# A change to a kernel

A Trainium2 kernel in raw Bass. Each change is traced through the code before it is run; then its result is given, and at the end why.

## The inputs

From the reference program:

~~~python
D_MODEL = 1024
BATCH = 1
SEQ = 1024
DEPTH = 2
DEC_BATCH = 1
DEC_SEQ = 1024
PAST_LEN = 128
N_MIXERS = 2
HEAD_DIM = 64
N_HEADS_A = 16
DILATIONS = ((128, 1), (512, 4), (2048, 16))
N_DIL = len(DILATIONS)
DIL_BLOCK_Q = 64
N_BUCKETS = 32
T5_MAX_DISTANCE = 1024
N_HEADS_B = 16
GRID_W = 64
NA_KH = 8
NA_KW = 16
NA_COL_BLOCK = 16
NA_KEY_COLS = NA_COL_BLOCK + NA_KW
N_GROUPS = 4
EXPERTS_PER_GROUP = 8
N_EXPERTS = N_GROUPS * EXPERTS_PER_GROUP
TOP_K = 2
D_EXPERT = 512
ALPHA = (2 * DEPTH) ** 0.25
BETA = (8 * DEPTH) ** -0.25
N_A_LAYERS = (DEPTH + 1) // 2
N_B_LAYERS = DEPTH // 2
LN_EPS = 1e-5
NEG_INF = -1e30
kernel_name = "hybrid_dilated_neighbourhood_hmoe_encoder"
_drawn_inputs = setup_inputs
def setup_inputs(seed: int = 0) -> dict:
    key = jax.random.key(seed)
    ks = jax.random.split(key, 17)
    f32 = jnp.float32
    def nrm(k, shape, scale):
        return jax.random.normal(k, shape, f32) * scale
    da = N_HEADS_A * HEAD_DIM
    db = N_HEADS_B * HEAD_DIM
    return {
        "x_prompt": nrm(ks[0], (BATCH, SEQ, D_MODEL), 1.0),
        "x_sample": nrm(ks[1], (DEC_BATCH, DEC_SEQ, D_MODEL), 1.0),
        "t5_table": nrm(ks[2], (N_BUCKETS, N_HEADS_A), 0.5),
        "w_qkv_a": nrm(ks[3], (N_A_LAYERS, D_MODEL, N_DIL * 3 * da), D_MODEL ** -0.5),
        "w_o_a": nrm(ks[4], (N_A_LAYERS, da, D_MODEL), BETA * da ** -0.5),
        "w_qkv_b": nrm(ks[5], (N_B_LAYERS, D_MODEL, 3 * db), D_MODEL ** -0.5),
        "w_o_b": nrm(ks[6], (N_B_LAYERS, db, D_MODEL), BETA * db ** -0.5),
        "rpb_b": nrm(ks[7], (N_B_LAYERS, N_HEADS_B, 2 * NA_KH - 1, 2 * NA_KW - 1), 0.5),
        "ln_g": 1.0 + nrm(ks[8], (DEPTH, 2, D_MODEL), 0.02),
        "ln_b": nrm(ks[9], (DEPTH, 2, D_MODEL), 0.02),
        "w_rg": nrm(ks[10], (DEPTH, D_MODEL, N_GROUPS), D_MODEL ** -0.5),
        "b_rg": nrm(ks[11], (DEPTH, N_GROUPS), 0.01),
        "w_re": nrm(ks[12], (DEPTH, D_MODEL, N_EXPERTS), D_MODEL ** -0.5),
        "b_re": nrm(ks[13], (DEPTH, N_EXPERTS), 0.01),
        "w1": nrm(ks[14], (DEPTH, N_EXPERTS, D_MODEL, D_EXPERT), D_MODEL ** -0.5),
        "w3": nrm(ks[15], (DEPTH, N_EXPERTS, D_MODEL, D_EXPERT), D_MODEL ** -0.5),
        "w2": nrm(ks[16], (DEPTH, N_EXPERTS, D_EXPERT, D_MODEL), BETA * D_EXPERT ** -0.5),
    }
def setup_inputs(seed=0):
    import zlib
    import numpy as np
    out = dict(_drawn_inputs(seed))
    spreads = {}
    factors = {'t5_table': 2.685, 'b_rg': 7.175, 'b_re': 6.652}
    for name, (base, spread) in spreads.items():
        noise = np.random.default_rng([zlib.crc32(name.encode()), seed]).standard_normal(out[name].shape)
        drawn = base * np.exp(spread * noise) if base else spread * noise
        out[name] = __import__('jax').numpy.asarray(drawn.astype(out[name].dtype))
    for name, factor in factors.items():
        out[name] = (out[name] * factor).astype(out[name].dtype)
    return out
~~~

## The kernel

This version passes the check below. Parts that the changes do not touch are left out, as marked.

~~~python
from contextlib import ExitStack, contextmanager
import math
import numpy as np
import concourse.bass as bass
from concourse import mybir
F32 = mybir.dt.float32
F32R = mybir.dt.float32r
BF16 = mybir.dt.bfloat16
I32 = mybir.dt.int32
U32 = mybir.dt.uint32
ALU = mybir.AluOpType
ACT = mybir.ActivationFunctionType
AX = mybir.AxisListType
P = 128
D = 1024
KC = D // P
# ... lines 17 to 19 left out
TILES = TOKENS // P
SEQ_TILES = SEQ // P
HALF = 512
HEADS = 16
HD = 64
PAIRS = HEADS // 2
# ... lines 26 to 35 left out
N_GROUPS = 4
# ... lines 37 to 41 left out
ALPHA = (2 * DEPTH) ** 0.25
# ... lines 43 to 84 left out
    cols = (kc[None] >= start[:, None]) & (kc[None] < start[:, None] + NA_KW)
    edge = np.where(cols, 0.0, NEG).astype(np.float32)
    t = np.arange(IN_TN) + IN_T0
    rows = (t[None] >= row[:, None] - NA_KH // 2) & (t[None] < row[:, None] + NA_KH // 2)
# ... lines 89 to 93 left out
        lo = min(max(2 * i - NA_KH // 2, 0), GRID_H - NA_KH)
        hi = min(max(2 * i + 1 - NA_KH // 2, 0), GRID_H - NA_KH) + NA_KH
# ... lines 96 to 122 left out
        self.x1 = dram("x1", (TOKENS, D))
# ... lines 124 to 129 left out
    def sem(name):
        taken.append(nc.alloc_semaphore(f"{tag}_{name}"))
        return taken[-1]
# ... lines 133 to 135 left out
def project_qkv(nc, tag, x, w, ident, classes, qT, kT, v, clear=(), bias=None):
    with ExitStack() as ctx:
        def sb(name, shape, dt=F32):
            return ctx.enter_context(nc.sbuf_tensor(f"{tag}_{name}", shape, dt))
        sem = ctx.enter_context(phase_semaphores(nc, tag))
        n_g = len(classes)
# ... lines 142 to 144 left out
        W_PARTS = 4
        WK = KC // W_PARTS
# ... lines 147 to 151 left out
        w_raw = sb("w_raw", [P, 2, KC, HALF])
# ... lines 153 to 155 left out
        ps_x = ctx.enter_context(nc.psum_tensor(f"{tag}_ps_x", [P, 2, 4, P], F32))
        ps_out = ctx.enter_context(nc.psum_tensor(f"{tag}_ps_out", [P, BANKS, HALF], F32))
        x_loaded = [sem(f"x_loaded{i}") for i in range(X_BUFS)]
        w_loaded = [sem(f"w_loaded{i}") for i in range(2)]
# ... lines 160 to 257 left out
                def load_x(i):
                    if i >= X_BUFS:
                        sp.wait_ge(x_turned, 2 * (i - X_BUFS) + 2)
                    sp.dma_start(x_rows[:, i % X_BUFS, :], x[bass.ts(i, P), :]).then_inc(x_loaded[i % X_BUFS], 16)
# ... lines 262 to 285 left out
                def turn(i):
                    pe.wait_ge(x_loaded[i % X_BUFS], 16 * (i // X_BUFS + 1))
                    for h in range(2):
                        if i >= 1:
                            pe.wait_ge(x_lo_done, 2 * (i - 1) + h + 1)
                        for k in range(4):
                            done = pe.transpose(ps_x[:, h, k, :], x_rows[:, i % X_BUFS, bass.ts(4 * h + k, P)],
                                                ident[:])
                        done.then_inc(x_turned, 1)
# ... lines 295 to 417 left out
        self.rows = ctx.enter_context(nc.sbuf_tensor("bias_rows_sb", [HEADS, N_ROW], F32))
        self.scratch, self.rpb, self.c_edge, self.c_inner = scratch, rpb, c_edge, c_inner
def bias_rows(nc, t5_table, c_bucket, rows):
    with ExitStack() as ctx:
        sem = ctx.enter_context(phase_semaphores(nc, "br"))
        table = ctx.enter_context(nc.sbuf_tensor("br_table", [N_BUCKETS + 1, HEADS], F32))
        select = ctx.enter_context(nc.sbuf_tensor("br_select", [N_BUCKETS + 1, N_ROW], F32))
        ps = ctx.enter_context(nc.psum_tensor("br_ps", [P, N_DIL, REL_ROW], F32))
# ... lines 426 to 445 left out
def dilated_attention(nc, ident, scratch):
# ... lines 447 to 462 left out
    with ExitStack() as ctx:
        def sb(name, shape, dt=F32):
            return ctx.enter_context(nc.sbuf_tensor(f"da_{name}", shape, dt))
        sem = ctx.enter_context(phase_semaphores(nc, "da"))
# ... lines 467 to 473 left out
        rows = sb("rows", [P, 2, JOBS, OROW])
        ps_s = ctx.enter_context(nc.psum_tensor("da_ps_s", [P, 4, 2, KEYS], F32))
        ps_t = ctx.enter_context(nc.psum_tensor("da_ps_t", [P, 2, 4, P], F32))
        ps_o = ctx.enter_context(nc.psum_tensor("da_ps_o", [P, 2, HALF], F32))
        padded = sem("padded")
# ... lines 479 to 482 left out
        exped = sem("exped")
# ... lines 484 to 486 left out
        stepped = sem("stepped")
# ... lines 488 to 492 left out
        with nc.Block() as block:
# ... lines 494 to 549 left out
            def _(pe):
                def scores(j):
# ... lines 552 to 557 left out
                    for head in range(2):
                        done = pe.matmul(ps_s[:, j % 4, head, 0:job["nk"]],
# ... lines 560 to 562 left out
                def transposes(j):
# ... lines 564 to 568 left out
                    for head in range(2):
                        for c in range(nc_):
                            done = pe.transpose(ps_t[:, j % 2, head * nc_ + c, :],
                                                prob[:, j % 2, head, bass.ts(c, P)], ident[:])
                    done.then_inc(turned, 1)
                def outputs(j):
# ... lines 575 to 579 left out
                    for head in range(2):
                        for c in range(nc_):
                            done = pe.matmul(ps_o[:, j % 2, bass.ts(head, V_COLS)], probT[:, j % 2, head * nc_ + c, :],
# ... lines 583 to 595 left out
            def _(dve):
                dve.memset(q_one[0:HD, :, :, 1, :], 0.0).then_inc(q_zeroed, 1)
                dve.memset(q_one[HD:P, :, :, 0, :], 0.0).then_inc(q_zeroed, 1)
                def add_bias(j):
# ... lines 600 to 606 left out
                    if j >= 3:
                        dve.wait_ge(exped, 2 * (j - 3) + 2)
                    dve.sem_inc(stepped, 1)
                    nk, col = job["nk"], job["bias"]
                    for head in range(2):
                        dve.tensor_tensor_reduce(
                            minus_s[:, j % 3, head, 0:nk], ps_s[:, j % 4, head, 0:nk],
                            bias[:, s, head, col:col + nk], -1.0, BIG, ALU.add, ALU.min,
                            rows[:, s, n, LOW + head:LOW + head + 1]).then_inc(biased, 1)
                def place(j):
# ... lines 617 to 619 left out
                    dve.tensor_copy(rows[:, u % 2, n, 0:LOW].rearrange("p (h x) -> p h x", h=2), own
# ... lines 621 to 628 left out
            def _(act):
                def store(u, g):
                    act.wait_ge(placed, u * JOBS + (g + 1) * SEQ_TILES)
                    for dst, src in out_rows(u, g):
                        act.dma_start(dst, src).then_inc(stored[u % 2], 16)
                def exps(j):
                    u, n, job = work[j]
                    for head in range(2):
# ... lines 637 to 639 left out
                        act.activation(prob[:, j % 2, head, 0:job["nk"]], minus_s[:, j % 3, head, 0:job["nk"]],
                                       ACT.Exp, bias=rows[:, u % 2, n, LOW + head:LOW + head + 1], scale=-1.0
                                       ).then_inc(exped, 1)
                def copy(j):
                    u, n, job = work[j]
                    act.wait_ge(turned, j + 1)
                    if j >= 2:
                        act.wait_ge(summed, j - 1)
                    m = 2 * job["nk"] // P
                    act.activation(probT[:, j % 2, 0:m, :], ps_t[:, j % 2, 0:m, :], ACT.Copy
                                   ).then_inc(turned_sb, 1)
                for j in range(ALL):
                    exps(j)
                    if j >= 1:
                        copy(j - 1)
                    if j >= SEQ_TILES + 5 and (j - 5) % SEQ_TILES == 0:
                        store(*divmod((j - 5) // SEQ_TILES - 1, N_DIL))
                copy(ALL - 1)
# ... lines 658 to 695 stand in the diff
        br = sb("br", [P, N_LOGITS])
        gain_sb = sb("gain", [P, D])
        shift_sb = sb("shift", [P, D])
# ... lines 699 to 711 stand in the diff
        stats = sb("stats", [P, 2, 6])
# ... lines 713 to 967 stand in the diff
            return ctx.enter_context(nc.sbuf_tensor(f"{tag}_{name}", shape, dt))
        self.logits = sb("logits", [P, TILES, N_GROUPS + N_EXPERTS])
        self.gates = sb("gates", [P, TILES, TOP_K])
        self.slots = sb("slots", [P, TILES, TOP_K], U32)
        self.table = sb("table", [1, 6, BLOCKS + 1], I32)
        (self.PACK, self.TOTAL, self.SIDE, self.FETCH, self.AHEAD, self.AFTER) = range(6)
def route_tokens(nc, tag, routing, c_iota, c_before, scratch):
    with ExitStack() as ctx:
        def sb(name, shape, dt=F32):
            return ctx.enter_context(nc.sbuf_tensor(f"{tag}_{name}", shape, dt))
        sem = ctx.enter_context(phase_semaphores(nc, tag))
        T, G, E, B = TILES, N_GROUPS, N_EXPERTS, BLOCKS + 1
        RING = 4
        iota = sb("iota", [P, B])
        before = sb("before", [P, P])
        ones = sb("ones", [P, P])
        rows = sb("rows", [P, RING, D])
        one = {n: sb(n, [P, T]) for n in ("g_max", "g_sum", "g_prob", "g_at", "max1", "at1", "max2", "at2", "gap",
                                          "gap_exp", "both", "share", "slot1", "slot2")}
        g_shift, g_exp, g_rank, g_one = (sb(n, [P, T, G]) for n in ("g_shift", "g_exp", "g_rank", "g_one"))
        masked, rank, one1, one2, both, base, picked = (sb(n, [P, T, E]) for n in (
            "masked", "rank", "one1", "one2", "chosen", "base", "picked"))
        totals, resets, running = (sb(n, [P, E, T]) for n in ("totals", "resets", "running"))
        steps = sb("steps", [P, MAX_BLOCKS_OF_ONE])
# ... lines 992 to 994 left out
        expert, change, used, new, count, side, fetch, ahead, after, none, pack = (sb(n, [1, B]) for n in (
            "expert", "change", "used", "new", "count", "side", "fetch", "ahead", "after", "none", "pack"))
        ps_before = ctx.enter_context(nc.psum_tensor(f"{tag}_ps_before", [P, T, E], F32))
        ps_total = ctx.enter_context(nc.psum_tensor(f"{tag}_ps_total", [P, T, E], F32))
        const_loaded = sem("const_loaded")
        chain = sem("chain")
        shifted = sem("shifted")
        exped = sem("exped")
# ... lines 1003 to 1007 left out
        logits, gates = routing.logits, routing.gates
# ... lines 1009 to 1014 left out
        with nc.Block() as block:
            @block.sync
            def _(sp):
                sp.dma_start(iota[:], c_iota).then_inc(const_loaded, 16)
                sp.dma_start(before[:], c_before).then_inc(const_loaded, 16)
# ... lines 1020 to 1025 left out
            def _(pool):
                pool.wait_ge(placed, 1)
                for t in range(TILES):
                    pool.wait_ge(rows_loaded[t % RING], 16 * (t // RING + 1))
                    for k in range(TOP_K):
                        pool.indirect_dma_start(
                            out=scratch.xs, out_offset=bass.IndirectOffsetOnAxis(
                                ap=routing.slots[:, t, k:k + 1], axis=0),
                            in_=rows[:, t % RING, :], in_offset=None).then_inc(scattered[t % RING], 16)
                for i in range(RING):
                    pool.wait_ge(scattered[i], 16 * TOP_K * (TILES // RING))
            @block.tensor
            def _(pe):
                pe.wait_ge(const_loaded, 32)
# ... lines 1040 to 1082 left out
                dve.tensor_tensor(o["gap"], o["max2"], o["max1"], ALU.subtract).then_inc(shifted, 1)
# ... lines 1084 to 1134 left out
def experts(nc, tag, routing, w1, w3, w2, ident, scratch):
    with ExitStack() as ctx:
        def sb(name, shape, dt=F32):
            return ctx.enter_context(nc.sbuf_tensor(f"{tag}_{name}", shape, dt))
        def ps(name, shape):
            return ctx.enter_context(nc.psum_tensor(f"{tag}_{name}", shape, F32))
        sem = ctx.enter_context(phase_semaphores(nc, tag))
        FC = D_EXPERT // P
# ... lines 1143 to 1156 left out
        ps_x = ps("ps_x", [P, 2, 4, P])
        ps_gate = ps("ps_gate", [P, D_EXPERT])
        ps_up = ps("ps_up", [P, D_EXPERT])
        ps_h = ps("ps_h", [P, FC, P])
# ... lines 1161 to 1163 left out
        x_loaded = sem("x_loaded")
# ... lines 1165 to 1191 left out
        def over_blocks(eng, body, start=1):
# ... lines 1193 to 1201 left out
                def load_x(b):
                    sp.wait_ge(x_turned, 2 * b + 2)
                    sp.dma_start(x_row[:], scratch.xs[bass.ds(b * P, P), :]).then_inc(x_loaded, 16)
# ... lines 1205 to 1248 left out
                def turn_x(b):
                    pe.wait_ge(x_loaded, 16 * b + 16)
                    for h in range(2):
                        if not first(b):
                            pe.wait_ge(x_lo, 2 * b + h - 1)
                        for k in range(4):
                            done = pe.transpose(ps_x[:, h, k, :], x_row[:, bass.ts(4 * h + k, P)], ident[:])
                        done.then_inc(x_turned, 1)
# ... lines 1257 to 1436 left out
        def sb(name, shape, dt=F32):
            return ctx.enter_context(nc.sbuf_tensor(f"{tag}_{name}", shape, dt))
        sem = ctx.enter_context(phase_semaphores(nc, tag))
        gain_sb = sb("gain", [P, D])
        shift_sb = sb("shift", [P, D])
        x1 = sb("x1", [P, RING, D])
# ... lines 1443 to 1445 left out
        stats = sb("stats", [P, 2, 6])
        mean_var = sb("mean_var", [P, 2, 2])
        power = sb("power", [P, 1])
        guess = sb("guess", [P, 2, 1])
        check, fix, rstd = (sb(n, [P, 1]) for n in ("check", "fix", "rstd"))
        centred = sb("centred", [P, D])
        x2 = sb("x2", [P, 2, D])
        ps_r = ctx.enter_context(nc.psum_tensor(f"{tag}_ps_r", [P, SETS, 2, HALF], F32))
        const_loaded = sem("const_loaded")
        x1_loaded = [sem(f"x1_loaded{i}") for i in range(RING)]
        gathered = [sem(f"gathered{i}") for i in range(RING)]
        ready = sem("ready")
        alphas_done = sem("alphas_done")
        weighted = sem("weighted")
        summed = sem("summed")
        halves = sem("halves")
        aggregated = sem("aggregated")
        var_done = sem("var_done")
        guessed = sem("guessed")
        checked = sem("checked")
        fixed = sem("fixed")
        rooted = sem("rooted")
        gained = sem("gained")
        done_rows = sem("done_rows")
        stepped = sem("stepped")
# ... lines 1471 to 1538 left out
                def measure(t):
                    u = t % 2
                    for h in range(2):
                        dve.wait_ge(summed, 2 * t + h + 1)
                        dve.bn_stats(stats[:, h, :], ps_r[:, t % SETS, h, :]).then_inc(halves, 1)
                    dve.wait_ge(halves, 2 * t + 2)
                    dve.sem_inc(stepped, 1)
                    dve.bn_aggr(mean_var[:, u, :], stats[:]).then_inc(aggregated, 1)
                    dve.wait_ge(aggregated, t + 1)
                    dve.tensor_scalar(mean_var[:, u, 1:2], mean_var[:, u, 1:2], LN_EPS, None, ALU.add
                                      ).then_inc(var_done, 1)
# ... lines 1550 to 1582 left out
        for head in range(2):
# ... lines 1584 to 1586 left out
        def sb(name, shape, dt=F32):
            return ctx.enter_context(nc.sbuf_tensor(f"ga_{name}", shape, dt))
        sem = ctx.enter_context(phase_semaphores(nc, "ga"))
# ... lines 1590 to 1596 left out
        rows = sb("rows", [P, 2, SEQ_TILES, OROW])
        ps_s = ctx.enter_context(nc.psum_tensor("ga_ps_s", [P, 2, 2, HALF], F32))
        ps_t = ctx.enter_context(nc.psum_tensor("ga_ps_t", [P, 2, 4, P], F32))
        ps_o = ctx.enter_context(nc.psum_tensor("ga_ps_o", [P, 2, HALF], F32))
# ... lines 1601 to 1604 left out
        stepped = sem("stepped")
        exped = sem("exped")
# ... lines 1607 to 1716 left out
                def store(u):
                    hp, s = units[u]
                    act.wait_ge(placed, (u + 1) * JOBS)
                    act.dma_start(scratch.o[0, bass.ts(s, SEQ), bass.ts(hp, OROW)].rearrange(
                        "(t p) n -> p t n", p=P), rows[:, s]).then_inc(stored[s], 16)
# ... lines 1722 to 1754 left out
    scratch = Scratch(nc)
    with nc.sbuf_tensor("ident", [P, P], F32) as ident:
# ... lines 1757 to 1792 left out
~~~

## The check

Each version is built for the chip and then run in the instruction-level simulator with its race detector on. The run must end, and the outputs must be finite and agree with the reference within bounds. A version can fail by a data race, a semaphore race, a deadlock, NaN or inf, wrong values, a read of memory that it has not written, or a refusal by the build. The simulator fills memory that was never written with NaN and refuses most reads of bytes that still belong to an earlier tile.

## Change 1, to the kernel above

~~~diff
--- before.py
+++ after.py
@@ -658,38 +658,23 @@
                 store(len(units) - 1, N_DIL - 1)
                 for i in range(2):
                     act.wait_ge(stored[i], 16 * N_STORE * PAIRS)
-def staged(eng, count, steps):
-    most = max(lag for lag, _ in steps)
-    first = most + (count - most) % 2
-    def turn(n):
-        for lag, fn in steps:
-            if 0 <= n - lag < count:
-                fn(n - lag, (n - lag) % 2)
-    for n in range(first):
-        turn(n)
-    with eng.Fori(0, (count - first) // 2) as i:
-        for w in range(2):
-            for lag, fn in steps:
-                fn(2 * i + (first + w - lag), (first + w - lag) % 2)
-    for n in range(count, count + most):
-        turn(n)
-def rounds(t, u):
-    return t // 2 + 1 if isinstance(t, int) else (t - u) // 2 + 1
 def first(t):
     return isinstance(t, int) and t == 0
 def row_broadcast(row):
     return bass.AP(row.tensor, row.offset, [[0, P], [1, row.shape[-1]]])
 def merge_and_norm(nc, tag, n_g, x, w_o, gain, shift, w_rg, b_rg, w_re, b_re, ident, logits, scratch):
     N_LOGITS = N_GROUPS + N_EXPERTS
-    MIX = 5 if n_g > 1 else 1
-    NORM = 8
+    W_PARTS = 4
+    WK = KC // W_PARTS
+    H_BANKS = 3
+    AHEAD = 3
     with ExitStack() as ctx:
         def sb(name, shape, dt=F32):
             return ctx.enter_context(nc.sbuf_tensor(f"{tag}_{name}", shape, dt))
         def ps(name, shape):
             return ctx.enter_context(nc.psum_tensor(f"{tag}_{name}", shape, F32))
         sem = ctx.enter_context(phase_semaphores(nc, tag))
-        w_raw = sb("w_raw", [P, 2, D])
+        w_raw = sb("w_raw", [P, KC, D])
         wo_hi = sb("wo_hi", [P, KC, D], F32R)
         wo_lo = sb("wo_lo", [P, KC, D], F32R)
         wr = sb("wr", [P, KC, P])
@@ -699,13 +684,10 @@
         o_in = sb("o_in", [P, 2, n_g, PAIRS * OROW])
         x_in = sb("x_in", [P, 2, D])
         low = sb("low", [P, HEADS])
-        gap = sb("gap", [P, n_g, HEADS])
-        part = sb("part", [P, n_g, HEADS])
-        mass = sb("mass", [P, n_g, HEADS])
+        gap, part, mass, weight = (sb(n, [P, n_g, HEADS]) for n in ("gap", "part", "mass", "weight"))
         total = sb("total", [P, HEADS])
         inverse = sb("inverse", [P, HEADS])
-        weight = sb("weight", [P, n_g, HEADS])
-        merged = sb("merged", [P, D])
+        merged = sb("merged", [P, 2, D])
         oT_hi = sb("oT_hi", [P, 2, KC, P], F32R)
         oT_lo = sb("oT_lo", [P, 2, KC, P], F32R)
         res = sb("res", [P, D])
@@ -713,255 +695,322 @@
         mean_var = sb("mean_var", [P, 2, 2])
         power = sb("power", [P, 1])
         guess = sb("guess", [P, 2, 1])
-        check = sb("check", [P, 1])
-        fix = sb("fix", [P, 1])
-        rstd = sb("rstd", [P, 1])
+        check, fix, rstd = (sb(n, [P, 1]) for n in ("check", "fix", "rstd"))
+        centred = sb("centred", [P, D])
         x1 = sb("x1", [P, 2, D])
         x1T = sb("x1T", [P, KC, P])
         ps_o = ps("ps_o", [P, 2, 4, P])
         ps_x = ps("ps_x", [P, 2, 4, P])
-        ps_h = ps("ps_h", [P, 2, HALF])
+        ps_h = ps("ps_h", [P, H_BANKS, HALF])
         ps_l = ps("ps_l", [P, P])
-        w_loaded = [sem(f"w_loaded{i}") for i in range(2)]
-        const_loaded = sem("const_loaded")
+        w_loaded = [sem(f"w_loaded{i}") for i in range(W_PARTS)]
+        norm_loaded, route_loaded = sem("norm_loaded"), sem("route_loaded")
         o_loaded = [sem(f"o_loaded{i}") for i in range(2)]
         x_loaded = [sem(f"x_loaded{i}") for i in range(2)]
-        padded = sem("padded")
-        wo_hi_done = sem("wo_hi_done")
-        wo_lo_done = sem("wo_lo_done")
-        mix = sem("mix")
-        small = sem("small")
-        stepped = sem("stepped")
-        outer = sem("outer")
-        exped = sem("exped")
-        middle = sem("middle")
-        merges = sem("merges")
-        o_turned = sem("o_turned")
-        o_hi = sem("o_hi")
-        o_lo = sem("o_lo")
-        projected = sem("projected")
-        added = sem("added")
-        normed = sem("normed")
-        guessed = sem("guessed")
-        x1_done = sem("x1_done")
-        scaled = sem("scaled")
-        x1_turned = sem("x1_turned")
-        x1T_done = sem("x1T_done")
-        routed = sem("routed")
-        logits_done = sem("logits_done")
         x1_stored = [sem(f"x1_stored{i}") for i in range(2)]
+        (padded, ready, wo_hi_done, wo_lo_done, lowest, gapped, exped, massed, totalled, inverted, weighted, scaled,
+         middle, outer, merges, o_turned, o_hi, o_lo, projected, added, halves, stepped, aggregated, var_done, guessed,
+         checked, gained, fixed, rooted, x1_done, x1_turned, x1T_done, routed, logits_done) = (sem(n) for n in (
+             "padded", "ready", "wo_hi_done", "wo_lo_done", "lowest", "gapped", "exped", "massed", "totalled",
+             "inverted", "weighted", "scaled", "middle", "outer", "merges", "o_turned", "o_hi", "o_lo", "projected",
+             "added", "halves", "stepped", "aggregated", "var_done", "guessed", "checked", "gained", "fixed", "rooted",
+             "x1_done", "x1_turned", "x1T_done", "routed", "logits_done"))
         def heads(slot, g):
             return o_in[:, slot, g].rearrange("p (a h d) -> p a h d", a=PAIRS, h=2)[:, :, :, 0:HD]
         def stat(slot, which):
             at = (LOW, HD)[which]
             return o_in[:, slot].rearrange("p g (a n) -> p g a n", n=OROW)[:, :, :, at:at + 2]
+        def by_pair(w):
+            return w.rearrange("p (a h) -> p a h", h=2)
+        def by_branch(w):
+            return w.rearrange("p g (a h) -> p g a h", h=2)
         def spread(w):
-            return w.rearrange("p (a h) -> p a h", h=2).unsqueeze(3).to_broadcast([P, PAIRS, 2, HD])
+            return by_pair(w).unsqueeze(3).to_broadcast([P, PAIRS, 2, HD])
         with nc.Block() as block:
             @block.sync
             def _(sp):
-                sp.dma_start(gain_sb[:], row_broadcast(gain)).then_inc(const_loaded, 16)
-                sp.dma_start(shift_sb[:], row_broadcast(shift)).then_inc(const_loaded, 16)
-                sp.dma_start(br[:, 0:N_GROUPS], row_broadcast(b_rg)).then_inc(const_loaded, 16)
-                sp.dma_start(br[:, N_GROUPS:], row_broadcast(b_re)).then_inc(const_loaded, 16)
-                sp.wait_ge(padded, 1)
-                sp.dma_start(wr[:, :, 0:N_GROUPS], w_rg.rearrange("(k p) n -> p k n", p=P)).then_inc(const_loaded, 16)
-                sp.dma_start(wr[:, :, N_GROUPS:N_LOGITS], w_re.rearrange("(k p) n -> p k n", p=P)
-                             ).then_inc(const_loaded, 16)
-                for k in range(KC):
-                    if k >= 2:
-                        sp.wait_ge(wo_lo_done, k - 1)
-                    sp.dma_start(w_raw[:, k % 2, :], w_o[bass.ts(k, P), :]).then_inc(w_loaded[k % 2], 16)
-                def load(t, u):
-                    sp.wait_ge(merges, t + 1)
-                    sp.dma_start(o_in[:, u], scratch.o[0:n_g, bass.ts(t, P), :].rearrange("g p n -> p g n")
-                                 ).then_inc(o_loaded[u], 16)
-                    sp.wait_ge(added, 2 * t + 2)
-                    sp.dma_start(x_in[:, u], x[bass.ts(t, P), :]).then_inc(x_loaded[u], 16)
-                staged(sp, TILES, [(0, load)])
+                def load_o(t):
+                    if t >= 2:
+                        sp.wait_ge(merges, t - 1)
+                    sp.dma_start(o_in[:, t % 2], scratch.o[0:n_g, bass.ts(t, P), :].rearrange("g p n -> p g n")
+                                 ).then_inc(o_loaded[t % 2], 16)
+                def load_x(t):
+                    if t >= 2:
+                        sp.wait_ge(added, 2 * (t - 2) + 2)
+                    sp.dma_start(x_in[:, t % 2], x[bass.ts(t, P), :]).then_inc(x_loaded[t % 2], 16)
+                load_o(0)
+                for i in range(W_PARTS):
+                    sp.dma_start(w_raw[:, WK * i:WK * i + WK, :],
+                                 w_o[WK * i * P:WK * (i + 1) * P, :].rearrange("(k p) n -> p k n", p=P)
+                                 ).then_inc(w_loaded[i], 16)
+                load_o(1)
+                load_x(0)
+                load_x(1)
+                for t in range(2, TILES + 2):
+                    if t < TILES:
+                        load_o(t)
+                    if t >= 4:
+                        load_x(t - 2)
             @block.tensor
             def _(pe):
-                pe.sem_inc(projected, 4)
-                pe.sem_inc(x1_turned, 4)
-                pe.sem_inc(routed, 1)
-                pe.wait_ge(const_loaded, 96)
-                def turn_x(t, u):
+                def turn_o(t):
+                    pe.wait_ge(merges, t + 1)
+                    for h in range(2):
+                        if t:
+                            pe.wait_ge(o_lo, 2 * (t - 1) + h + 1)
+                        for k in range(4):
+                            done = pe.transpose(ps_o[:, h, k, :], merged[:, t % 2, bass.ts(4 * h + k, P)], ident[:])
+                        done.then_inc(o_turned, 1)
+                def project(t, h):
+                    pe.wait_ge(o_lo, 2 * t + 2)
+                    bank, cols = (2 * t + h) % H_BANKS, bass.ts(h, HALF)
+                    if 2 * t + h >= H_BANKS:
+                        pe.wait_ge(added, 2 * t + h - H_BANKS + 1)
+                    for k in range(KC):
+                        if t == 0:
+                            pe.wait_ge(wo_lo_done, k // WK + 1)
+                        parts = ((oT_hi[:, t % 2, k], wo_hi[:, k, cols]), (oT_hi[:, t % 2, k], wo_lo[:, k, cols]),
+                                 (oT_lo[:, t % 2, k], wo_hi[:, k, cols]))
+                        for m, (stationary, moving) in enumerate(parts):
+                            done = pe.matmul(ps_h[:, bank, :], stationary, moving, start=(k == 0 and m == 0),
+                                             stop=(k == KC - 1 and m == 2))
+                    done.then_inc(projected, 1)
+                def turn_x(t):
                     pe.wait_ge(x1_done, t + 1)
                     for h in range(2):
-                        pe.wait_ge(x1T_done, 2 * t + h + 1)
+                        if t:
+                            pe.wait_ge(x1T_done, 2 * (t - 1) + h + 1)
                         for k in range(4):
-                            done = pe.transpose(ps_x[:, h, k, :], x1[:, u, bass.ts(4 * h + k, P)], ident[:])
+                            done = pe.transpose(ps_x[:, h, k, :], x1[:, t % 2, bass.ts(4 * h + k, P)], ident[:])
                         done.then_inc(x1_turned, 1)
-                def turn_o(t, u):
-                    pe.wait_ge(merges, t + 3)
-                    for h in range(2):
-                        pe.wait_ge(o_lo, 2 * t + h + 1)
-                        for k in range(4):
-                            done = pe.transpose(ps_o[:, h, k, :], merged[:, bass.ts(4 * h + k, P)], ident[:])
-                        done.then_inc(o_turned, 1)
-                def project(t, u):
-                    pe.wait_ge(o_lo, 2 * t + 4)
-                    pe.wait_ge(wo_lo_done, KC)
-                    for h in range(2):
-                        pe.wait_ge(added, 2 * t + h + 3)
-                        for k in range(KC):
-                            cols = bass.ts(h, HALF)
-                            parts = ((oT_hi[:, u, k], wo_hi[:, k, cols]), (oT_hi[:, u, k], wo_lo[:, k, cols]),
-                                     (oT_lo[:, u, k], wo_hi[:, k, cols]))
-                            for m, (stationary, moving) in enumerate(parts):
-                                done = pe.matmul(ps_h[:, h, :], stationary, moving, start=(k == 0 and m == 0),
-                                                 stop=(k == KC - 1 and m == 2))
-                        done.then_inc(projected, 1)
-                def route(t, u):
-                    pe.wait_ge(x1T_done, 2 * t + 4)
-                    pe.wait_ge(logits_done, t + 1)
+                def route(t):
+                    pe.wait_ge(x1T_done, 2 * t + 2)
+                    if t == 0:
+                        pe.wait_ge(route_loaded, 64)
+                    else:
+                        pe.wait_ge(logits_done, t)
                     for k in range(KC):
                         done = pe.matmul(ps_l[:], x1T[:, k, :], wr[:, k, :], start=(k == 0), stop=(k == KC - 1))
                     done.then_inc(routed, 1)
-                staged(pe, TILES, [(2, turn_x), (0, turn_o), (0, project), (2, route)])
+                turn_o(0)
+                for t in range(TILES):
+                    project(t, 0)
+                    if t + 1 < TILES:
+                        turn_o(t + 1)
+                    if t >= 2:
+                        turn_x(t - 2)
+                    project(t, 1)
+                    if t >= 2:
+                        route(t - 2)
+                for t in range(TILES - 2, TILES):
+                    turn_x(t)
+                    route(t)
             @block.scalar
             def _(act):
-                act.sem_inc(x1T_done, 2)
-                for i in range(2):
-                    act.sem_inc(x1_stored[i], 16)
-                for k in range(KC):
-                    act.wait_ge(w_loaded[k % 2], 16 * (k // 2 + 1))
-                    act.activation(wo_hi[:, k, :], w_raw[:, k % 2, :], ACT.Copy).then_inc(wo_hi_done, 1)
-                def exp(t, u):
+                def exp(t):
                     if n_g > 1:
-                        act.wait_ge(mix, MIX * t + 2)
+                        act.wait_ge(gapped, t + 1)
                         act.activation(part[:], gap[:], ACT.Exp).then_inc(exped, 1)
-                def store(t, u):
-                    act.wait_ge(x1_done, t + 1)
-                    act.dma_start(scratch.x1[bass.ts(t, P), :], x1[:, u, :]).then_inc(x1_stored[u], 16)
-                def copy_x(t, u):
-                    for h in range(2):
-                        act.wait_ge(x1_turned, 2 * t + h + 5)
-                        act.wait_ge(routed, t + 1)
-                        act.activation(x1T[:, 4 * h:4 * h + 4, :], ps_x[:, h], ACT.Copy).then_inc(x1T_done, 1)
-                def hi(t, u):
+                def scale(t):
+                    if n_g > 1:
+                        act.wait_ge(weighted, t + 1)
+                        for g in (0, 2):
+                            for head in range(HEADS):
+                                rows = heads(t % 2, g)[:, head // 2, head % 2, :]
+                                done = act.activation(rows, rows, ACT.Copy, scale=weight[:, g, head:head + 1])
+                        done.then_inc(scaled, 1)
+                def hi(t):
                     for h in range(2):
                         act.wait_ge(o_turned, 2 * t + h + 1)
-                        act.wait_ge(projected, 2 * t + 2)
-                        act.activation(oT_hi[:, u, 4 * h:4 * h + 4, :], ps_o[:, h], ACT.Copy).then_inc(o_hi, 1)
-                staged(act, TILES, [(0, exp), (2, store), (2, copy_x), (0, hi)])
+                        if t >= 2:
+                            act.wait_ge(projected, 2 * (t - 2) + 2)
+                        act.activation(oT_hi[:, t % 2, 4 * h:4 * h + 4, :], ps_o[:, h], ACT.Copy).then_inc(o_hi, 1)
+                def copy_x(t):
+                    for h in range(2):
+                        act.wait_ge(x1_turned, 2 * t + h + 1)
+                        if t:
+                            act.wait_ge(routed, t)
+                        act.activation(x1T[:, 4 * h:4 * h + 4, :], ps_x[:, h], ACT.Copy).then_inc(x1T_done, 1)
+                def store(t):
+                    act.wait_ge(x1_done, t + 1)
+                    act.dma_start(scratch.x1[bass.ts(t, P), :], x1[:, t % 2, :]).then_inc(x1_stored[t % 2], 16)
+                act.dma_start(gain_sb[:], row_broadcast(gain)).then_inc(norm_loaded, 16)
+                act.dma_start(shift_sb[:], row_broadcast(shift)).then_inc(norm_loaded, 16)
+                act.dma_start(br[:, 0:N_GROUPS], row_broadcast(b_rg)).then_inc(route_loaded, 16)
+                act.dma_start(br[:, N_GROUPS:], row_broadcast(b_re)).then_inc(route_loaded, 16)
+                act.wait_ge(padded, 1)
+                act.dma_start(wr[:, :, 0:N_GROUPS], w_rg.rearrange("(k p) n -> p k n", p=P)).then_inc(route_loaded, 16)
+                act.dma_start(wr[:, :, N_GROUPS:N_LOGITS], w_re.rearrange("(k p) n -> p k n", p=P)
+                              ).then_inc(route_loaded, 16)
+                exp(0)
+                scale(0)
+                for i in range(W_PARTS):
+                    ks = slice(WK * i, WK * i + WK)
+                    act.wait_ge(w_loaded[i], 16)
+                    act.activation(wo_hi[:, ks, :], w_raw[:, ks, :], ACT.Copy).then_inc(wo_hi_done, 1)
+                hi(0)
+                for t in range(1, AHEAD):
+                    exp(t)
+                    scale(t)
+                for t in range(TILES):
+                    if t + AHEAD < TILES:
+                        exp(t + AHEAD)
+                        scale(t + AHEAD)
+                    if t + 1 < TILES:
+                        hi(t + 1)
+                    if t >= 2:
+                        copy_x(t - 2)
+                    if t >= 1:
+                        store(t - 1)
+                store(TILES - 1)
+                for t in range(TILES - 2, TILES):
+                    copy_x(t)
                 for i in range(2):
-                    act.wait_ge(x1_stored[i], 16 * (TILES // 2 + 1))
+                    act.wait_ge(x1_stored[i], 16 * (TILES // 2))
             @block.gpsimd
             def _(pool):
-                pool.memset(power[:], -0.5).then_inc(scaled, 1)
-                pool.wait_ge(scaled, 1)
-                pool.wait_ge(const_loaded, 96)
-                def weigh_middle(t, u):
-                    if n_g > 1:
-                        pool.wait_ge(mix, MIX * t + 5)
-                        pool.tensor_tensor(heads(u, 1), heads(u, 1), spread(weight[:, 1, :]), ALU.mult
-                                           ).then_inc(middle, 1)
-                def guess_root(t, u):
-                    pool.wait_ge(normed, NORM * t + 4)
-                    pool.tensor_tensor(guess[:, u], mean_var[:, u, 1:2], power[:], ALU.pow).then_inc(guessed, 1)
-                def affine(t, u):
-                    pool.wait_ge(normed, NORM * t + 8)
-                    pool.tensor_tensor(x1[:, u], x1[:, u], gain_sb[:], ALU.mult).then_inc(scaled, 1)
-                    pool.wait_ge(scaled, t + 2)
-                    pool.tensor_tensor(x1[:, u], x1[:, u], shift_sb[:], ALU.add).then_inc(x1_done, 1)
-                staged(pool, TILES, [(0, weigh_middle), (1, guess_root), (1, affine)])
+                pool.memset(power[:], -0.5).then_inc(ready, 1)
+                pool.wait_ge(ready, 1)
+                for t in range(TILES):
+                    pool.wait_ge(var_done, t + 1)
+                    pool.tensor_tensor(guess[:, t % 2], mean_var[:, t % 2, 1:2], power[:], ALU.pow).then_inc(guessed, 1)
             @block.vector
             def _(dve):
-                dve.sem_inc(merges, 2)
-                dve.sem_inc(o_lo, 2)
-                dve.sem_inc(added, 4)
-                dve.sem_inc(logits_done, 1)
-                dve.memset(wr[:], 0.0).then_inc(padded, 1)
-                dve.wait_ge(const_loaded, 96)
-                for k in range(KC):
-                    dve.wait_ge(wo_hi_done, k + 1)
-                    dve.tensor_tensor(wo_lo[:, k, :], w_raw[:, k % 2, :], wo_hi[:, k, :].bitcast(F32), ALU.subtract
-                                      ).then_inc(wo_lo_done, 1)
-                def mix_branches(t, u):
-                    dve.wait_ge(o_loaded[u], 16 * rounds(t, u))
-                    dense = merged[:].rearrange("p (a h d) -> p a h d", a=PAIRS, h=2)
+                def dense(t):
+                    return merged[:, t % 2].rearrange("p (a h d) -> p a h d", a=PAIRS, h=2)
+                def merged_free(t):
+                    if t >= 2:
+                        dve.wait_ge(o_turned, 2 * (t - 2) + 2)
+                def weigh_first(t):
+                    u = t % 2
+                    dve.wait_ge(o_loaded[u], 16 * (t // 2 + 1))
                     if n_g == 1:
-                        dve.reciprocal(weight[:, 0, :].rearrange("p (a h) -> p a h", h=2), stat(u, 1)[:, 0]
-                                       ).then_inc(mix, 1)
-                        dve.wait_ge(mix, t + 1)
-                        if not first(t):
-                            dve.wait_ge(o_turned, 2 * t)
-                        dve.tensor_tensor(dense, heads(u, 0), spread(weight[:, 0, :]), ALU.mult).then_inc(merges, 1)
+                        if t:
+                            dve.wait_ge(merges, t)
+                        dve.reciprocal(by_pair(weight[:, 0, :]), stat(u, 1)[:, 0]).then_inc(weighted, 1)
+                        dve.wait_ge(weighted, t + 1)
+                        merged_free(t)
+                        dve.tensor_tensor(dense(t), heads(u, 0), spread(weight[:, 0, :]), ALU.mult).then_inc(merges, 1)
                         return
-                    base = MIX * t
-                    dve.tensor_reduce(low[:].rearrange("p (a h) -> p a h", h=2),
-                                      stat(u, 0).rearrange("p g a h -> p a h g"), AX.X, ALU.min).then_inc(mix, 1)
-                    dve.wait_ge(mix, base + 1)
-                    dve.tensor_tensor(gap[:].rearrange("p g (a h) -> p g a h", h=2),
-                                      low[:].rearrange("p (a h) -> p a h", h=2).unsqueeze(1).to_broadcast(
-                                          [P, n_g, PAIRS, 2]), stat(u, 0), ALU.subtract).then_inc(mix, 1)
+                    dve.tensor_reduce(by_pair(low[:]), stat(u, 0).rearrange("p g a h -> p a h g"), AX.X, ALU.min
+                                      ).then_inc(lowest, 1)
+                    dve.wait_ge(lowest, t + 1)
+                    dve.tensor_tensor(by_branch(gap[:]), by_pair(low[:]).unsqueeze(1).to_broadcast([P, n_g, PAIRS, 2]),
+                                      stat(u, 0), ALU.subtract).then_inc(gapped, 1)
+                def weigh_rest(t):
+                    if n_g == 1:
+                        return
+                    u = t % 2
                     dve.wait_ge(exped, t + 1)
-                    dve.tensor_tensor(mass[:].rearrange("p g (a h) -> p g a h", h=2),
-                                      part[:].rearrange("p g (a h) -> p g a h", h=2), stat(u, 1), ALU.mult
-                                      ).then_inc(mix, 1)
-                    dve.wait_ge(mix, base + 3)
-                    dve.tensor_reduce(total[:], mass[:].rearrange("p g h -> p h g"), AX.X, ALU.add).then_inc(mix, 1)
-                    dve.wait_ge(mix, base + 4)
-                    dve.reciprocal(inverse[:], total[:]).then_inc(small, 1)
-                    dve.wait_ge(small, 3 * t + 1)
+                    dve.tensor_tensor(by_branch(mass[:]), by_branch(part[:]), stat(u, 1), ALU.mult).then_inc(massed, 1)
+                    dve.wait_ge(massed, t + 1)
+                    dve.tensor_reduce(total[:], mass[:].rearrange("p g h -> p h g"), AX.X, ALU.add
+                                      ).then_inc(totalled, 1)
+                    dve.wait_ge(totalled, t + 1)
+                    dve.reciprocal(inverse[:], total[:]).then_inc(inverted, 1)
+                    dve.wait_ge(inverted, t + 1)
                     dve.tensor_tensor(weight[:], part[:], inverse[:].unsqueeze(1).to_broadcast([P, n_g, HEADS]),
-                                      ALU.mult).then_inc(mix, 1)
-                    dve.wait_ge(mix, base + 5)
-                    dve.tensor_tensor(heads(u, 0), heads(u, 0), spread(weight[:, 0, :]), ALU.mult)\
-                       .then_inc(small, 1)
-                    dve.tensor_tensor(heads(u, 2), heads(u, 2), spread(weight[:, 2, :]), ALU.mult)\
-                       .then_inc(small, 1)
-                    dve.wait_ge(small, 3 * t + 3)
-                    if not first(t):
-                        dve.wait_ge(o_turned, 2 * t)
-                    dve.tensor_tensor(dense, heads(u, 0), heads(u, 2), ALU.add).then_inc(outer, 1)
+                                      ALU.mult).then_inc(weighted, 1)
+                    dve.wait_ge(weighted, t + 1)
+                    dve.tensor_tensor(heads(u, 1), heads(u, 1), spread(weight[:, 1, :]), ALU.mult).then_inc(middle, 1)
+                def blend(t):
+                    if n_g == 1:
+                        return
+                    u = t % 2
+                    dve.wait_ge(scaled, t + 1)
+                    merged_free(t)
+                    dve.wait_ge(middle, t + 1)
+                    dve.tensor_tensor(dense(t), heads(u, 0), heads(u, 1), ALU.add).then_inc(outer, 1)
                     dve.wait_ge(outer, t + 1)
-                    dve.wait_ge(middle, t + 1)
-                    dve.tensor_tensor(dense, dense, heads(u, 1), ALU.add).then_inc(merges, 1)
-                def add_residual(t, u):
-                    dve.wait_ge(x_loaded[u], 16 * rounds(t, u))
-                    if not first(t):
-                        dve.wait_ge(normed, NORM * t)
-                    for h in range(2):
-                        dve.wait_ge(projected, 2 * t + h + 5)
-                        dve.scalar_tensor_tensor(out=res[:, bass.ts(h, HALF)], in0=x_in[:, u, bass.ts(h, HALF)],
-                                                 scalar=ALPHA, in1=ps_h[:, h, :], op0=ALU.mult, op1=ALU.add
-                                                 ).then_inc(added, 1)
-                def lo(t, u):
+                    dve.tensor_tensor(dense(t), dense(t), heads(u, 2), ALU.add).then_inc(merges, 1)
+                def lo(t):
                     for h in range(2):
                         dve.wait_ge(o_hi, 2 * t + h + 1)
-                        at = (slice(None), u, slice(4 * h, 4 * h + 4))
+                        at = (slice(None), t % 2, slice(4 * h, 4 * h + 4))
                         dve.tensor_tensor(oT_lo[at], ps_o[:, h], oT_hi[at].bitcast(F32), ALU.subtract
                                           ).then_inc(o_lo, 1)
-                def norm(t, u):
-                    base = NORM * t
+                def add_residual(t):
+                    dve.wait_ge(x_loaded[t % 2], 16 * (t // 2 + 1))
+                    if t:
+                        dve.wait_ge(gained, t)
                     for h in range(2):
-                        dve.wait_ge(added, 2 * t + h + 5)
-                        dve.bn_stats(stats[:, h, :], res[:, bass.ts(h, HALF)]).then_inc(normed, 1)
-                    dve.wait_ge(normed, base + 2)
+                        dve.wait_ge(projected, 2 * t + h + 1)
+                        dve.scalar_tensor_tensor(out=res[:, bass.ts(h, HALF)], in0=x_in[:, t % 2, bass.ts(h, HALF)],
+                                                 scalar=ALPHA, in1=ps_h[:, (2 * t + h) % H_BANKS, :], op0=ALU.mult,
+                                                 op1=ALU.add).then_inc(added, 1)
+                def measure(t):
+                    u = t % 2
+                    for h in range(2):
+                        dve.wait_ge(added, 2 * t + h + 1)
+                        dve.bn_stats(stats[:, h, :], res[:, bass.ts(h, HALF)]).then_inc(halves, 1)
+                    dve.wait_ge(halves, 2 * t + 2)
                     dve.sem_inc(stepped, 1)
-                    dve.bn_aggr(mean_var[:, u, :], stats[:]).then_inc(normed, 1)
-                    dve.wait_ge(normed, base + 3)
+                    dve.bn_aggr(mean_var[:, u, :], stats[:]).then_inc(aggregated, 1)
+                    dve.wait_ge(aggregated, t + 1)
                     dve.tensor_scalar(mean_var[:, u, 1:2], mean_var[:, u, 1:2], LN_EPS, None, ALU.add
-                                      ).then_inc(normed, 1)
+                                      ).then_inc(var_done, 1)
+                def centre(t):
+                    u = t % 2
                     dve.wait_ge(guessed, t + 1)
                     dve.scalar_tensor_tensor(out=check[:], in0=mean_var[:, u, 1:2], scalar=guess[:, u],
-                                             in1=guess[:, u], op0=ALU.mult, op1=ALU.mult).then_inc(normed, 1)
-                    dve.wait_ge(normed, base + 5)
-                    dve.tensor_scalar(fix[:], check[:], -0.5, 1.5, ALU.mult, ALU.add).then_inc(normed, 1)
-                    dve.wait_ge(normed, base + 6)
-                    dve.tensor_tensor(rstd[:], guess[:, u], fix[:], ALU.mult).then_inc(normed, 1)
-                    dve.wait_ge(normed, base + 7)
-                    dve.wait_ge(x1_stored[u], 16 * rounds(t, u))
-                    dve.wait_ge(x1_turned, 2 * t + 2)
-                    dve.tensor_scalar(x1[:, u], res[:], mean_var[:, u, 0:1], rstd[:], ALU.subtract, ALU.mult
-                                      ).then_inc(normed, 1)
-                def keep_logits(t, u):
-                    dve.wait_ge(routed, t + 2)
-                    at = logits[:, t] if isinstance(t, int) else logits[:, bass.ds(t, 1)].rearrange("p a n -> p (a n)")
-                    dve.tensor_tensor(at, ps_l[:, 0:N_LOGITS], br[:], ALU.add).then_inc(logits_done, 1)
-                staged(dve, TILES, [(0, mix_branches), (1, add_residual), (0, lo), (1, norm), (3, keep_logits)])
+                                             in1=guess[:, u], op0=ALU.mult, op1=ALU.mult).then_inc(checked, 1)
+                    if t:
+                        dve.wait_ge(x1_done, t)
+                    else:
+                        dve.wait_ge(norm_loaded, 32)
+                    dve.scalar_tensor_tensor(out=centred[:], in0=res[:], scalar=mean_var[:, u, 0:1], in1=gain_sb[:],
+                                             op0=ALU.subtract, op1=ALU.mult).then_inc(gained, 1)
+                def finish(t):
+                    u = t % 2
+                    dve.wait_ge(checked, t + 1)
+                    dve.tensor_scalar(fix[:], check[:], -0.5, 1.5, ALU.mult, ALU.add).then_inc(fixed, 1)
+                    dve.wait_ge(fixed, t + 1)
+                    dve.tensor_tensor(rstd[:], guess[:, u], fix[:], ALU.mult).then_inc(rooted, 1)
+                    dve.wait_ge(rooted, t + 1)
+                    dve.wait_ge(gained, t + 1)
+                    if t >= 2:
+                        dve.wait_ge(x1_stored[u], 16 * (t // 2))
+                        dve.wait_ge(x1_turned, 2 * (t - 2) + 2)
+                    dve.scalar_tensor_tensor(out=x1[:, u], in0=centred[:], scalar=rstd[:], in1=shift_sb[:],
+                                             op0=ALU.mult, op1=ALU.add).then_inc(x1_done, 1)
+                def keep_logits(t):
+                    dve.wait_ge(routed, t + 1)
+                    dve.tensor_tensor(logits[:, t], ps_l[:, 0:N_LOGITS], br[:], ALU.add).then_inc(logits_done, 1)
+                dve.memset(wr[:], 0.0).then_inc(padded, 1)
+                weigh_first(0)
+                weigh_rest(0)
+                blend(0)
+                for i in range(W_PARTS):
+                    ks = slice(WK * i, WK * i + WK)
+                    dve.wait_ge(wo_hi_done, i + 1)
+                    dve.tensor_tensor(wo_lo[:, ks, :], w_raw[:, ks, :], wo_hi[:, ks, :].bitcast(F32), ALU.subtract
+                                      ).then_inc(wo_lo_done, 1)
+                lo(0)
+                dve.wait_ge(route_loaded, 64)
+                for t in range(1, AHEAD):
+                    weigh_first(t)
+                    weigh_rest(t)
+                    blend(t)
+                for t in range(TILES + 1):
+                    if t >= 1:
+                        add_residual(t - 1)
+                        measure(t - 1)
+                    if t + AHEAD < TILES:
+                        weigh_first(t + AHEAD)
+                    if t >= 1:
+                        centre(t - 1)
+                    if t + AHEAD < TILES:
+                        weigh_rest(t + AHEAD)
+                    if t >= 1:
+                        finish(t - 1)
+                    if t + 1 < TILES:
+                        lo(t + 1)
+                    if t + AHEAD < TILES:
+                        blend(t + AHEAD)
+                    if t >= 3:
+                        keep_logits(t - 3)
+                for t in range(TILES - 2, TILES):
+                    keep_logits(t)
 class Routing:
     def __init__(self, ctx, nc, tag):
         def sb(name, shape, dt=F32):
~~~

### Trace

1. The diff, hunk by hunk:
 - The helpers `staged` and `rounds` go; `first` stays.
 - `W_PARTS`, `WK`, `H_BANKS`, `AHEAD` are new, and `w_raw` becomes `[P, KC, D]`.
 - `merged` doubles, and `centred` is new.
 - `ps_h` gets three banks.
 - Semaphores are split into one per operation; the pre-credits by `sem_inc` go.
 - sync: preloads o and x, and loads the weight in four parts.
 - tensor: Python loops, with route and turn_x two tiles late.
 - scalar: constant loads and a new `scale` in place over branches 0 and 2.
 - gpsimd: only the root guess.
 - vector: mixing three tiles ahead, the norm as two `scalar_tensor_tensor`, and logits three late.

2. Names. Are `staged` and `rounds` used elsewhere? The printed users (`turn_x` in `experts`, `measure` in the last norm) use `first` or plain `t % 2`; other callers are in left-out lines, so none shows. `gap`, `part`, `mass`, `weight` are all `[P, n_g, HEADS]` as before.

3. SBUF space. In KiB: `w_raw`, `wo_hi`, `wo_lo` 96; `wr` 4; gain and shift 8; `x_in` 8; `merged` 8; oT pair 16; `res` 4; `centred` 4; `x1` 8; `x1T` 4: 160 in all. `o_in` depends on OROW, whose line is left out; the `heads` and `stat` slices fit 132, giving 2*3*8*132*4 = 25344 B. That is about 186 KiB with the small tiles, against about 208 usable by the Trainium skill's SBUF page. Tensors held by the callers are not all printed, but the printed `logits` and `ident` cost under 3 KiB. About 20 KiB remains.

4. PSUM space. `ps_o` 4 KiB, `ps_x` 4 KiB, `ps_h` 6 KiB, `ps_l` 512 B: banks 0-1, 2-3, 4-6, 7. Eight banks exactly, each group within one bank.

5. Sync loads. `load_o(t)` waits `merges` t-1, so blend(t-2) has finished with the slot. Its second read of heads 2 carries the `merges` increment, and the earlier read is closed by `wait_ge(outer, t + 1)`. The vector engine passed `o_loaded` for t-2 before that, so two loads never share a pending count. `load_x(t)` waits `added` 2(t-2)+2, both reads of that slot. The loop reaches t = 17, giving load_x(15); loads 0..15 all occur.

6. Weights. Each `w_loaded[i]` has one load. `wo_hi` part i waits 16; `wo_lo` part i waits `wo_hi_done` i+1. project(0) waits `wo_lo_done` k//2+1, so k=7 needs 4. Nothing overwrites `w_raw`.

7. Does `scale` see loaded bytes and final weights? It waits `weighted` t+1, set after the vector engine passed `o_loaded`. `rows` is `[P, 64]`, its scale a `[P,1]` pointer, which ACTIVATE takes per the skill's ScalarE page; Copy computes weight times value. Meanwhile the vector engine writes only branch 1. The stat columns lie outside the 64 columns, and their last read (`massed`) precedes `weighted`.

8. Only the last of 32 activations increments `scaled`. Does this cover the other 31? They write disjoint rows, on one engine, and the Trainium skill's PSUM page calls the ScalarE queue strict FIFO, with engine-attached updates on completion. It does not say in so many words that completions keep order, so a small doubt stays. The datapath is one pipeline with the same function throughout, which supports ordered completion.

9. Reuse of small tiles. `weight` is rewritten in weigh_rest(t+1), after blend(t) passed `scaled` t+1 and `middle` t+1. `gap` is rewritten after `exped` t+1. `part` is rewritten by exp(t+1) after `gapped` t+2, issued after the vector engine waited `weighted` t+1. `low`: its reader precedes `exped`. With n_g = 1, `if t: dve.wait_ge(merges, t)` guards `weight`, and ACT's exp and scale do nothing.

10. `merged`: blend(2) waits `o_turned` 2, blend(15) waits 28 = tiles 0..13, each the previous user of the slot. `turn_o(t)` waits `merges` t+1.

11. `ps_o` and oT. turn_o(t) half h waits `o_lo` 2(t-1)+h+1; that `lo` waited `o_hi`, so both readers are done and ScalarE and VectorE never read one bank together. `hi(t)` waits `projected` 2(t-2)+2 before oT_hi is replaced; `lo(t)` inherits this through `o_hi`.

12. `ps_h` ring: index 2t+h. Index 3 (t=1, h=1) uses bank 0 and waits `added` 1, the read of index 0. Index 31 uses bank 1 and waits 29, the read of index 28, also bank 1. The vector read waits `projected` index+1. It closes.

13. Route path. turn_x(t) waits `x1T_done` of t-1 per half; copy_x(t) waits `routed` t before replacing x1T; route(t) waits `x1T_done` 2t+2 and `logits_done` t. The first waits `route_loaded` 64, all four loads, two of which follow `padded`. The vector engine also waits 64 before reading `br`.

14. Norm. `stats` is replaced after `aggregated` is waited; `res` after `gained` t; `centred` and `rstd` after `x1_done` t, which centre waits. `mean_var` and `guess` slots return two tiles later, after `rooted` and `gained`. The check reads var through `guessed`, which Pool gave after `var_done`. Formula: (res-mean)*gain, then *rstd + shift; the same norm. x1[u] waits `x1_stored` 16*(t//2) and `x1_turned` 2(t-2)+2; at t=15 that is 112 and 28, matching stores 1,3..13 and turns 0..13.

15. Deadlock at the start. Vector memset gives `padded`; ACT passes it, exp(0) and scale(0) answer the vector engine, blend(0) gives `merges` 1, PE turns, ACT does the weight highs and hi(0), vector lo(0). blend(2) needs turn_o(0). At vector t=0, weigh_first(3) needs `merges` 2, done; lo(1) needs hi(1), which follows scale(3) on ACT, and weigh_rest(3) precedes lo(1). blend(3) needs turn_o(1), which follows project(0,0), and all its inputs are ready.

16. Middle, vector trip t=6. add_residual(5) needs project(5,1), which needs `added` 9, done at trip 5. weigh_rest(9) needs exp(9), first in ACT trip 6; ACT trip 5 ends with store(4) (x1_done 5, vector trip 5) and copy_x(3) (PE trip 5). PE route(3) needs logits_done 3 = keep_logits(2), the end of vector trip 5, and that needs route(2) of PE trip 4. finish(5) needs store(3) and turn_x(3), both in trips before. lo(7) needs turn_o(7) in PE trip 6, after project(6,0), which waits `added` 10, done. load_o(9) comes behind load_x(6), whose wait of `added` 10 is also met at trip 5. For n_g = 1, weigh_first(9) needs turn_o(7) earlier in the trip; still only project(6,0) and lo(6) stand before it. No cycle.

17. End. Vector trip 16 does add_residual(15), finish(15), keep_logits(13); route(13) is in PE trip 15 and waits keep_logits(12). route(14) waits copy_x(14), which follows store(15), which follows finish(15), and none of these waits on route(14). keep_logits(14) and (15) follow. Stores total 8 per slot, 128 = `16 * (TILES // 2)`.

18. Weighing. No certain fault stands. The riskiest access is the in-place scaling, closed by `dve.wait_ge(scaled, t + 1)` together with ScalarE's ordered queue; unprinted callers and resident tensors leave residual doubt. The forecast is a pass.

Verdict before the run: it passes the check (chance of passing: 85 in 100).

### Result

The version passed the check. It also gave the right result on a Trainium2 chip.

## Why change 1 passed

A near version deadlocked:

~~~text
DeadlockException: Deadlock detected!
simulate(): machine quiescent with 73 timeline(s) still parked — deadlock:
  core 0 I-21332: parked on SemWait { wait: SyncWait { sync_type: semaphore, id: 132, ant_name: Some("a_mn_added"), wait_mode: sem_ge_imm, wait_value: Some(2), wait_reg: None }, receive_overhead_ns: 0 }
  core 0 I-21474: parked on SemWait { wait: SyncWait { sync_type: semaphore, id: 130, ant_name: Some("a_mn_o_lo"), wait_mode: sem_ge_imm, wait_value: Some(4), wait_reg: None }, receive_overhead_ns: 29 }
~~~

From that version to this one:

~~~diff
--- before.py
+++ after.py
@@ -747,7 +747,9 @@
                 load_x(0)
                 load_x(1)
-                for t in range(2, TILES):
-                    load_o(t)
-                    load_x(t)
+                for t in range(2, TILES + 2):
+                    if t < TILES:
+                        load_o(t)
+                    if t >= 4:
+                        load_x(t - 2)
             @block.tensor
             def _(pe):
@@ -852,6 +854,4 @@
                     scale(t)
                 for t in range(TILES):
-                    if t >= 1:
-                        store(t - 1)
                     if t + AHEAD < TILES:
                         exp(t + AHEAD)
@@ -861,4 +861,6 @@
                     if t >= 2:
                         copy_x(t - 2)
+                    if t >= 1:
+                        store(t - 1)
                 store(TILES - 1)
                 for t in range(TILES - 2, TILES):
@@ -884,4 +886,6 @@
                     dve.wait_ge(o_loaded[u], 16 * (t // 2 + 1))
                     if n_g == 1:
+                        if t:
+                            dve.wait_ge(merges, t)
                         dve.reciprocal(by_pair(weight[:, 0, :]), stat(u, 1)[:, 0]).then_inc(weighted, 1)
                         dve.wait_ge(weighted, t + 1)
~~~

The riskiest place is the order of the sync queue against the mixing that runs `AHEAD = 3` tiles ahead. In this version `load_x(t - 2)` is issued only under `if t >= 4`, so no `load_x` with a wait stands before `load_o(3)`, and `load_o(5)` stands behind `load_x(2)`, whose wait for `added` 2 is met at vector trip 1; `weigh_first(5)` comes at trip 2.

The near version issued `load_x(t)` straight after `load_o(t)`. There `load_x(2)` waits `added` 2, which `add_residual(0)` gives at vector trip 1. Trip 0 first needs `weigh_first(3)`, hence `load_o(3)`, which is queued behind `load_x(2)`. That closes the cycle. I-21332, parked on `a_mn_added` 2, is likely `load_x(2)`. I-21474, parked on `a_mn_o_lo` 4, is likely `project(1, 0)`, starved because `lo(1)` follows `weigh_first(3)`.

A second cycle stood on the scalar queue when branches are mixed: `store(0)` ahead of `exp(4)` needs `finish(0)`, which follows `weigh_rest(4)`, which needs `exp(4)`. The near run stopped before it, so it was not run. Here `store(t - 1)` comes after `exp(t + AHEAD)`.

The rule, from the code and the message: a queue parked on a wait issues nothing behind it.

The trace in hindsight. Step 16 decided it: it recounted `load_o(9)` behind `load_x(6)`, `added` 10 met at vector trip 5, and `exp(9)` first in ACT trip 6 with `store(4)` ahead of it at the end of trip 5. These are the two orders that the near version had wrong. Step 15 reached the first trip but said only "needs `merges` 2, done", without noting that no `load_x` with a wait stands before `load_o(3)`. The result settles the doubt of step 3 about unprinted resident tensors, and that of step 2 about callers of the removed helpers. For step 8, the simulator and one right chip result agree with ordered completion on ScalarE, without proving it. Step 3 guessed the left-out `OROW`.

To carry over. When work is moved several tiles ahead in a kernel of in-order queues, check for each early consumer that no instruction issued before its load or its exp waits on a later step of that same consumer's engine.
